# A change to a kernel

A Trainium2 kernel in raw Bass. Each change is traced through the code before it is run; then its result is given, and at the end why.

## The inputs

From the reference program:

~~~python
D_MODEL = 1024
BATCH = 1
SEQ = 512
DEPTH = 1
DEC_BATCH = 1
DEC_SEQ = 512
PAST_LEN = 128
GRID_W = 64
POOL_WINDOWS = (2, 4, 8, 16)
POOL_GROUP = 128
POOL_WIDTH = POOL_GROUP * len(POOL_WINDOWS)
N_HEADS = 8
N_KV_HEADS = 2
HEAD_DIM = 64
Q_WIDTH = N_HEADS * HEAD_DIM
KV_WIDTH = N_KV_HEADS * HEAD_DIM
ROPE_THETA = 10000.0
Q_BLOCK = 128
IN_WIDTH = POOL_WIDTH + Q_WIDTH + 2 * KV_WIDTH + 2 * D_MODEL
N_KEYS = 128
N_EXPERTS = N_KEYS * N_KEYS
PEER_HEADS = 8
PEER_QDIM = 256
PEER_HALF = PEER_QDIM // 2
PEER_TOPK = 16
TOKEN_CHUNK = 128
EPS = 1e-6
kernel_name = "hybrid_pool_gqa_peer_encoder"
_drawn_inputs = setup_inputs
def setup_inputs(seed: int = 0) -> dict:
    key = jax.random.key(seed)
    ks = jax.random.split(key, 17)
    f32 = jnp.float32
    nrm = lambda k, shape: jax.random.normal(k, shape, f32)
    return {
        "x_prompt": nrm(ks[0], (BATCH, SEQ, D_MODEL)),
        "x_sample": nrm(ks[1], (DEC_BATCH, DEC_SEQ, D_MODEL)),
        "g_mix": 1.0 + 0.05 * nrm(ks[2], (DEPTH, D_MODEL)),
        "w_in": nrm(ks[3], (DEPTH, D_MODEL, IN_WIDTH)) * D_MODEL ** -0.5,
        "pool_w": nrm(ks[4], (DEPTH, len(POOL_WINDOWS), POOL_GROUP, POOL_GROUP)) * POOL_GROUP ** -0.5,
        "pool_scale": 1.0 + 0.1 * nrm(ks[5], (DEPTH, POOL_WIDTH)),
        "q_norm": 1.0 + 0.05 * nrm(ks[6], (DEPTH, HEAD_DIM)),
        "k_norm": 1.0 + 0.05 * nrm(ks[7], (DEPTH, HEAD_DIM)),
        "w_pool_out": nrm(ks[8], (DEPTH, POOL_WIDTH, D_MODEL)) * POOL_WIDTH ** -0.5,
        "w_attn_out": nrm(ks[9], (DEPTH, Q_WIDTH, D_MODEL)) * Q_WIDTH ** -0.5,
        "w_out": nrm(ks[10], (DEPTH, D_MODEL, D_MODEL)) * D_MODEL ** -0.5,
        "g_ffn": 1.0 + 0.05 * nrm(ks[11], (DEPTH, D_MODEL)),
        "w_query": nrm(ks[12], (DEPTH, D_MODEL, PEER_HEADS * PEER_QDIM)) * D_MODEL ** -0.5,
        "sub_keys": nrm(ks[13], (DEPTH, PEER_HEADS, 2, N_KEYS, PEER_HALF)) * PEER_HALF ** -0.5,
        "expert_u": nrm(ks[14], (DEPTH, N_EXPERTS, D_MODEL)) * D_MODEL ** -0.5,
        "expert_v": nrm(ks[15], (DEPTH, N_EXPERTS, D_MODEL)) * 0.25,
        "g_final": 1.0 + 0.05 * nrm(ks[16], (D_MODEL,)),
    }
def setup_inputs(seed=0):
    import zlib
    import numpy as np
    out = dict(_drawn_inputs(seed))
    spreads = {}
    factors = {'q_norm': 8.0, 'k_norm': 8.0}
    for name, (base, spread) in spreads.items():
        noise = np.random.default_rng([zlib.crc32(name.encode()), seed]).standard_normal(out[name].shape)
        drawn = base * np.exp(spread * noise) if base else spread * noise
        out[name] = __import__('jax').numpy.asarray(drawn.astype(out[name].dtype))
    for name, factor in factors.items():
        out[name] = (out[name] * factor).astype(out[name].dtype)
    return out
~~~

## The kernel

This version passes the check below. Parts that the changes do not touch are left out, as marked.

~~~python
from contextlib import ExitStack
import concourse.bass as bass
from concourse import mybir
ALU = mybir.AluOpType
ACT = mybir.ActivationFunctionType
AX = mybir.AxisListType
F32 = mybir.dt.float32
U32 = mybir.dt.uint32
P = 128
BATCHES = 2
T = 512
D = 1024
TT = T // P
KD = D // P
WINDOWS = (2, 4, 8, 16)
GROUPS = len(WINDOWS)
HEADS, KV_HEADS, HD = 8, 2, 64
PAIRS = HEADS // KV_HEADS
POOL_W, Q_W, KV_W = GROUPS * P, HEADS * HD, KV_HEADS * HD
# ... lines 20 to 23 left out
PEER_HEADS, N_KEYS, TOPK = 8, 128, 16
HALVES = 2 * PEER_HEADS
EPS = 1e-6
CHUNK = 256
LOWEST = -3.0e38
CAND_RUNS = []
CAND = 0
# ... lines 31 to 37 left out
EDGE = 8
BAND_W = 3 * P + 2 * EDGE
BANKS = 6
WSLOTS = 4
RING = 8
BODY = 2 * RING
# ... lines 44 to 50 stand in the diff
    for k in range(KD):
        yield (b, "hT", k), None
    for c in range(2):
# ... lines 54 to 86 left out
    for k in range(KD):
        yield (b, "h2T", k), None
    for c in range(HALVES // 2):
        for hp in (2 * c, 2 * c + 1):
# ... lines 91 to 96 stand in the diff
        JOB[_job] = len(JOB)
        if _chunk is not None:
            if _chunk not in LAST_JOB:
                CHUNKS.append(_chunk)
            LAST_JOB[_chunk] = _job
# ... lines 102 to 108 stand in the diff
    with ctx:
        def sb(name, shape, dt=F32):
            return ctx.enter_context(nc.sbuf_tensor(name, shape, dt))
        def sem(name):
            return ctx.enter_context(nc.semaphore(name))
        def sems(name, n):
            return [sem(f"{name}{i}") for i in range(n)]
        banks = [ctx.enter_context(nc.psum_tensor(f"bank{i}", [P, 512], F32)) for i in range(BANKS)]
        o_banks = [ctx.enter_context(nc.psum_tensor(f"o_bank{i}", [P, PAIRS, P], F32)) for i in range(2)]
        wslot = sb("wslot", [P, WSLOTS, KD * CHUNK])
        keys_sb = sb("keys_sb", [P, WSLOTS, 2 * N_KEYS])
        region_a = sb("region_a", [P, TT * D])
        region_b = sb("region_b", [P, TT * D])
# ... lines 122 to 136 stand in the diff
        qk_norm_sb = sb("qk_norm_sb", [P, 2, HD])
        g_row = sb("g_row", [P, D])
        idx = sb("idx", [P, BATCHES, TT * SLOTS], U32)
        idx_now = sb("idx_now", [P, 2, RING], U32)
        gate = sb("gate", [P, BATCHES, TT, SLOTS])
        dots = sb("dots", [P, TT * SLOTS])
        dots_now = sb("dots_now", [P, BODY])
        stat = sb("stat", [P, 3, TT])
# ... lines 145 to 148 left out
        xa = region_b[:, :].rearrange("p (t d) -> p t d", t=TT)
        hT = region_a[:, :].rearrange("p (k t) -> p k t", k=KD)
        gate_pool = region_b[:, :].rearrange("p (k t) -> p k t", k=KD)
# ... lines 152 to 165 stand in the diff
        probsT = region_s[:, 3 * T:5 * T].rearrange("p (a s) -> p a s", a=2)
        peer_q = region_s[:, 0:2 * T].rearrange("p (a t) -> p a t", a=2)
        score = region_s[:, 2 * T:6 * T].rearrange("p (a t n) -> p a t n", a=4, t=TT)
# ... lines 169 to 173 left out
        best_at = scratch(TT * HALVES * TOPK // 2).bitcast(mybir.dt.uint16).rearrange(
            "p (t a k) -> p t a k", t=TT, a=HALVES)
        sel_f = scratch(HALVES * TOPK).rearrange("p (a k) -> p a k", a=HALVES)
# ... lines 177 to 182 stand in the diff
        keys_loaded = sems("keys_loaded", WSLOTS)
        x_loaded = sems("x_loaded", TT)
        res_loaded = sem("res_loaded")
        first_loaded, consts_loaded = sem("first_loaded"), sem("consts_loaded")
        g_loaded = sem("g_loaded")
        act_step, dve_step = sem("act_step"), sem("dve_step")
        std_ready = sem("std_ready")
        xr_ready = sem("xr_ready")
        head_sq_ready, head_std_ready, roped = sem("head_sq_ready"), sem("head_std_ready"), sem("roped")
        pool_merged = sem("pool_merged")
        max_ready, exp_ready, probs_ready = sem("max_ready"), sem("exp_ready"), sem("probs_ready")
        merged_ready, x1_ready = sem("merged_ready"), sem("x1_ready")
        std2_ready, h2_ready = sem("std2_ready"), sem("h2_ready")
        halves_done = sem("halves_done")
        top_ready, top_exp = sem("top_ready"), sem("top_exp")
        idx_ready = sem("idx_ready")
        row_landed = sems("row_landed", RING)
# ... lines 200 to 205 stand in the diff
            eng.wait_ge(bank_filled[n % BANKS], n // BANKS + 1)
            return banks[n % BANKS]
        def moved(eng, *job):
            n = JOB[job]
            eng.wait_ge(bank_freed[n % BANKS], n // BANKS + 1)
        def frees(*job):
            return bank_freed[JOB[job] % BANKS]
        block = ctx.enter_context(nc.Block())
        @block.sync
        def _(sp):
# ... lines 216 to 229 left out
            for b in range(BATCHES):
                if b:
                    load_x(b)
                for n, chunk in enumerate(chunk_order(b)):
# ... lines 234 to 253 left out
                    else:
                        w = w_out if name == "out" else w_query
                        src = w[:, c * CHUNK:(c + 1) * CHUNK].rearrange("(k p) n -> p k n", p=P)
                        dst = dst.rearrange("p (k n) -> p k n", k=KD)
                    sp.dma_start(dst, src).then_inc(w_loaded[m % WSLOTS], 16)
                    if name == "query":
                        sp.dma_start(keys_sb[:, m % WSLOTS, :],
                                     keysT[:, c * 2 * N_KEYS:(c + 1) * 2 * N_KEYS]).then_inc(
                                         keys_loaded[m % WSLOTS], 16)
                    if b == 0 and n == 3:
                        sp.dma_start(rope[:], rope_c).then_inc(consts_loaded, 16)
                        sp.dma_start(qk_norm_sb[:, 0, :], q_norm.partition_broadcast(P)).then_inc(consts_loaded, 16)
                        sp.dma_start(qk_norm_sb[:, 1, :], k_norm.partition_broadcast(P)).then_inc(consts_loaded, 16)
                        sp.dma_start(band[:], band_c).then_inc(consts_loaded, 16)
                        sp.dma_start(pool_w_sb[:], pool_w.rearrange("g c d -> c g d")).then_inc(consts_loaded, 16)
                        sp.dma_start(pool_scale_sb[:], pool_scale).then_inc(consts_loaded, 16)
                        sp.dma_start(iota[:], iota_c).then_inc(consts_loaded, 16)
                        sp.dma_start(g_row[:], g_ffn.partition_broadcast(P)).then_inc(g_loaded, 16)
                    if name == "out" and c == 1:
# ... lines 273 to 278 stand in the diff
            count = 0
            for n in range(m % WSLOTS, m + 1, WSLOTS):
                count += 2 if CHUNKS[n][1] == "attn_out" else 1
            eng.wait_ge(w_loaded[m % WSLOTS], 16 * count)
            return m % WSLOTS
        @block.tensor
        def _(pe):
            def fill(*job):
                n = JOB[job]
                if n >= BANKS:
                    pe.wait_ge(bank_freed[n % BANKS], n // BANKS)
                return banks[n % BANKS]
            def done(ins, *job):
                ins.then_inc(bank_filled[JOB[job] % BANKS], 1)
            def turned(job, src):
                bank = fill(*job)
                for t in range(TT):
                    ins = nc.tensor.transpose(bank[:, t * P:(t + 1) * P], src(t), ident[:])
                done(ins, *job)
            def token_major(job, chunk, lhs, tp):
                slot = chunk_landed(pe, chunk)
                w = wslot[:, slot, :].rearrange("p (k n) -> p k n", k=KD)
                bank = fill(*job)
# ... lines 302 to 317 left out
            for b in range(BATCHES):
# ... lines 319 to 412 left out
                pe.wait_ge(merged_ready, KD * (b + 1))
                for c in range(D // CHUNK):
                    for tp in range(2):
# ... lines 416 to 422 stand in the diff
                    for hp in (2 * c, 2 * c + 1):
                        feature_major((b, "query", hp), (b, "query", c), h2T, hp % 2 * P, KD)
# ... lines 425 to 427 left out
                    for hp in (2 * c, 2 * c + 1):
                        moved(pe, b, "query", hp)
                        bank = fill(b, "keys", hp)
                        for t in range(TT):
                            ins = nc.tensor.matmul(bank[:, t * P:(t + 1) * P],
                                                   peer_q[:, hp % 2, t * P:(t + 1) * P],
# ... lines 434 to 439 stand in the diff
            def link(ins):
                n_act[0] += 1
                ins.then_inc(act_step, 1)
                act.wait_ge(act_step, n_act[0])
            def move(dst, job, func=ACT.Identity, scale=1.0, view=None):
                bank = filled(act, *job)
                src = bank[:] if view is None else view(bank)
                nc.scalar.activation(dst, src, func, scale=scale).then_inc(frees(*job), 1)
            def norm1(b):
                if b:
                    act.wait_ge(idx_ready, TT * b)
                for t in range(TT):
                    act.wait_ge(x_loaded[t], 16 * (b + 1))
                    link(nc.scalar.activation(junk, xa[:, t, :], ACT.Square, accum_out=stat[:, 0, t:t + 1]))
                nc.scalar.activation(stat[:, 0, :], stat[:, 0, :], ACT.Sqrt, bias=eps[:],
                                     scale=1.0 / D).then_inc(std_ready, 1)
            def projections(b):
# ... lines 457 to 460 left out
                pair = lambda bank: bank[:].rearrange("p (t n) -> p t n", t=2)
# ... lines 462 to 509 left out
            def norm2(b):
                for t in range(TT):
                    act.wait_ge(x1_ready, b * 8 + 8)
                    link(nc.scalar.activation(junk, x1s[b][:, t, :], ACT.Square, accum_out=stat[:, 1, t:t + 1]))
                nc.scalar.activation(stat[:, 1, :], stat[:, 1, :], ACT.Sqrt, bias=eps[:],
                                     scale=1.0 / D).then_inc(std2_ready, 1)
            def queries(b):
                for k in range(KD):
                    move(h2T[:, k, :], (b, "h2T", k))
                for c in range(HALVES // 2):
                    for hp in (2 * c, 2 * c + 1):
                        move(peer_q[:, hp % 2, :], (b, "query", hp))
                    for hp in (2 * c, 2 * c + 1):
                        if hp >= 4:
                            act.wait_ge(halves_done, b * HALVES + hp - 3)
                        move(score[:, hp % 4, :, :], (b, "keys", hp),
                             view=lambda bank: bank[:].rearrange("p (t n) -> p t n", t=TT))
            def gate_exp(b, t):
                act.wait_ge(top_ready, b * TT + t + 1)
# ... lines 529 to 538 stand in the diff
                act.wait_ge(y_ready, b * TT + t + 1)
                act.dma_start(ys[b][0, t * P:(t + 1) * P, :], x1s[b][:, t, :]).then_inc(y_stored, 16)
            act.wait_ge(dve_step, 1)
            norm1(0)
# ... lines 543 to 546 left out
            queries(0)
            for t in range(TT):
                gate_exp(0, t)
# ... lines 550 to 564 stand in the diff
        @block.gpsimd
# ... lines 566 to 573 stand in the diff
                                n0 = i * BODY + base + t * SLOTS + half * RING
                                pool.wait_ge(rows_used, n0 + 1)
                                pool.sem_inc(slot_ok, 1)
                                nc.gpsimd.tensor_copy(
                                    idx_now[:, half, :],
                                    idx[:, b, bass.ds(i * BODY + t * SLOTS + half * RING, RING)]).then_inc(idx_staged, 1)
                                pool.wait_ge(idx_staged, (i * 2 + half + 1) + (base + t * SLOTS) // RING)
                                for r in range(RING):
                                    pool.wait_ge(rows_used, n0 + r + 1)
                                    pool.sem_inc(slot_ok, 1)
                                    nc.gpsimd.indirect_dma_start(
                                        ring[:, r, :], None, table,
                                        bass.IndirectOffsetOnAxis(ap=idx_now[:, half, r:r + 1], axis=0)).then_inc(row_landed[r], 16)
        @block.vector
        def _(dve):
            n_dve = [0]
            def step(ins):
                n_dve[0] += 1
                ins.then_inc(dve_step, 1)
            def sync():
                dve.wait_ge(dve_step, n_dve[0])
            def link(ins):
                step(ins)
                sync()
            def norm1(b):
                dve.wait_ge(std_ready, b + 1)
                link(nc.vector.reciprocal(stat[:, 0, :], stat[:, 0, :]))
                for t in range(TT):
                    nc.vector.tensor_scalar(xa[:, t, :], xa[:, t, :], stat[:, 0, t:t + 1], None,
                                            ALU.mult).then_inc(xr_ready, 1)
# ... lines 604 to 641 left out
            def pool_out(b):
                for d in range(KD):
                    bank = filled(dve, b, "pool_out", d)
                    nc.vector.tensor_tensor(merged[:, d, :], gate_pool[:, d, :], bank[:],
                                            ALU.mult).then_inc(frees(b, "pool_out", d), 1)
# ... lines 647 to 660 left out
            def attention(b, first, last):
                if first == 0:
                    row_max(b, 0)
                for i in range(first, last):
                    if i + 1 < n_att:
                        row_max(b, i + 1)
                    normalise(b, i)
            def attn_out(b, first, last):
                for d in range(first, last):
                    moved(dve, b, "gate_attn", d)
                    bank = filled(dve, b, "attn_out", d)
                    g = gate_attn[:, d % 2, :]
                    nc.vector.tensor_tensor(g, g, bank[:], ALU.mult).then_inc(frees(b, "attn_out", d), 1)
                    moved(dve, b, "attn_out", d)
                    nc.vector.tensor_tensor(merged[:, d, :], merged[:, d, :], g, ALU.add).then_inc(merged_ready, 1)
            def out(b):
                dve.wait_ge(res_loaded, 16 * (b + 1))
                for c in range(D // CHUNK):
                    for tp in range(2):
                        bank = filled(dve, b, "out", c, tp)
                        x = x1s[b][:, 2 * tp:2 * tp + 2, c * CHUNK:(c + 1) * CHUNK]
                        ins = nc.vector.tensor_tensor(x, x, bank[:].rearrange("p (t n) -> p t n", t=2), ALU.add)
                        ins.then_inc(frees(b, "out", c, tp), 1)
                for c in range(D // CHUNK):
                    for tp in range(2):
                        moved(dve, b, "out", c, tp)
                dve.sem_inc(x1_ready, 8)
            def norm2(b):
                if b == 0:
                    dve.wait_ge(g_loaded, 16)
# ... lines 691 to 698 stand in the diff
                for t in range(TT):
                    step(nc.vector.max(best[:, t, hp, 0:8], s[:, t, :]))
# ... lines 701 to 710 left out
                for t in range(TT):
                    ins = nc.vector.max_index(best_at[:, t, hp, 8:16], best[:, t, hp, 8:16], s[:, t, :])
                ins.then_inc(halves_done, 1)
            def candidates(out, first, second):
                for a, rows, cols, off in CAND_RUNS:
                    dst = out[:, :, off:off + rows * cols]
# ... lines 717 to 726 left out
            def merge(b, t):
# ... lines 728 to 756 left out
                found = sel_f[:, PEER_HEADS:, :]
                link(nc.vector.tensor_copy(pos, pos_i))
# ... lines 759 to 765 stand in the diff
                nc.vector.tensor_copy(idx[:, b, t * SLOTS:(t + 1) * SLOTS].rearrange("p (h k) -> p h k", k=TOPK),
                                      found).then_inc(idx_ready, 1)
                link(nc.vector.tensor_copy(cand[:, :, 0:1], top[:, :, 0:1]))
                nc.vector.tensor_tensor(top, top, cand[:, :, 0:1].to_broadcast([P, PEER_HEADS, TOPK]),
                                        ALU.subtract).then_inc(top_ready, 1)
                dve.wait_ge(top_exp, b * TT + t + 1)
# ... lines 772 to 803 stand in the diff
                link(nc.vector.reciprocal(stat[:, 2, t:t + 1], stat[:, 2, t:t + 1]))
                nc.vector.scalar_tensor_tensor(out=x1s[b][:, t, :], in0=x1s[b][:, t, :], scalar=stat[:, 2, t:t + 1],
                                               in1=g_row[:], op0=ALU.mult, op1=ALU.mult).then_inc(y_ready, 1)
            step(nc.vector.memset(eps[:], EPS))
            dve.sem_inc(rows_used, RING)
# ... lines 809 to 813 left out
            out(0)
            norm2(0)
# ... lines 816 to 844 stand in the diff
    s, t = np.arange(T)[:, None], np.arange(T)[None, :]
    for g, w in enumerate(WINDOWS):
        lo, hi = np.clip(t - w // 2, 0, T), np.clip(t + w - w // 2, 0, T)
        m = ((s >= lo) & (s < hi)) / (hi - lo).astype(np.float32) - (s == t)
        for kind, tile in enumerate((0, 1, TT - 1)):
# ... lines 850 to 856 left out
    for axis, pos in enumerate((tok // GRID_W, tok % GRID_W)):
        ang = pos.astype(np.float32)[:, :, None] * inv.astype(np.float32)
# ... lines 859 to 865 stand in the diff
    import numpy as np
    import concourse.bacc as bacc
# ... lines 868 to 870 left out
    arrays = {
        "x_prompt": a["x_prompt"], "x_sample": a["x_sample"], "w_in": a["w_in"][0], "pool_w": a["pool_w"][0],
        "w_pool_out": a["w_pool_out"][0], "w_attn_out": a["w_attn_out"][0], "w_out": a["w_out"][0],
# ... lines 874 to 879 stand in the diff
    }
    nc = bacc.Bacc("TRN2", target_bir_lowering=False, num_devices=1)
# ... lines 882 to 891 left out
~~~

## The check

Each version is built for the chip and then run in the instruction-level simulator with its race detector on. The run must end, and the outputs must be finite and agree with the reference within bounds. A version can fail by a data race, a semaphore race, a deadlock, NaN or inf, wrong values, a read of memory that it has not written, or a refusal by the build. The simulator fills memory that was never written with NaN and refuses most reads of bytes that still belong to an earlier tile.

## Change 1, to the kernel above

~~~diff
--- before.py
+++ after.py
@@ -44,7 +44,19 @@
 SUB = 2 * BODY
 SLOTS = PEER_HEADS * TOPK
 SUBS = SLOTS // SUB
-PHASE = TT * SLOTS
+GATHERED = (TT, 1)
+DENSE = TT - GATHERED[1]
+DENSE_T = DENSE * P
+PHASE_START = {(0, 0): 0, (0, 1): GATHERED[0] * SLOTS, (1, 0): 2 * GATHERED[0] * SLOTS,
+               (1, 1): (2 * GATHERED[0] + GATHERED[1]) * SLOTS}
+BLOCK = 32
+BLOCKS = DENSE_T // BLOCK
+OH_RING = 8
+COLS_BESIDE = {(0, 1): 6, (1, 0): 4, (1, 1): 4}
+COLS_START = {(0, 1): 0}
+COLS_START[(1, 0)] = COLS_START[(0, 1)] + GATHERED[0] * SUBS * COLS_BESIDE[(0, 1)]
+COLS_START[(1, 1)] = COLS_START[(1, 0)] + GATHERED[1] * SUBS * COLS_BESIDE[(1, 0)]
+assert COLS_START[(1, 1)] + GATHERED[1] * SUBS * COLS_BESIDE[(1, 1)] == N_KEYS
 def attention_steps():
     return [(t, j, half) for t in range(TT) for j in range(PAIRS) for half in range(KV_HEADS)]
 def jobs_of(b):
@@ -91,6 +103,8 @@
             yield (b, "query", hp), (b, "query", c)
         for hp in (2 * c, 2 * c + 1):
             yield (b, "keys", hp), (b, "query", c)
+    for t in range(GATHERED[b], TT):
+        yield (b, "chosen", t), None
 JOB, CHUNKS, LAST_JOB = {}, [], {}
 for _b in range(BATCHES):
     for _job, _chunk in jobs_of(_b):
@@ -102,7 +116,7 @@
 def chunk_order(b):
     return [c for c in CHUNKS if c[0] == b]
 def encoder_kernel(nc, x_prompt, x_sample, w_in, pool_w, w_pool_out, w_attn_out, w_out, w_query,
-                   keysT, expert_u, expert_v, g_mix, pool_scale, q_norm, k_norm, g_ffn, g_final,
+                   keysT, expert_u, expert_v, expert_uT, g_mix, pool_scale, q_norm, k_norm, g_ffn, g_final,
                    ident_c, band_c, rope_c, iota_c, y_prompt, y_sample):
     xs, ys = (x_prompt, x_sample), (y_prompt, y_sample)
     ctx = ExitStack()
@@ -122,15 +136,14 @@
         region_c = sb("region_c", [P, TT * D])
         h2 = sb("h2", [P, TT, D])
         ring = sb("ring", [P, RING, D])
-        region_p = sb("region_p", [P, TT * POOL_W])
-        region_m = sb("region_m", [P, GROUPS * T])
+        region_p = sb("region_p", [P, TT * POOL_W + GROUPS * T])
         region_q = sb("region_q", [P, TT * QKV_W + 2 * QK_HEADS * HD])
         region_s = sb("region_s", [P, 6 * T])
         gate_attn = sb("gate_attn", [P, 2, T])
         ident = sb("ident", [P, P])
         band = sb("band", [P, GROUPS, BAND_W])
         rope = sb("rope", [P, TT, 2, HD])
-        iota = sb("iota", [P, CAND])
+        iota = sb("iota", [P, P])
         pool_w_sb = sb("pool_w_sb", [P, GROUPS, P])
         g_mix_sb = sb("g_mix_sb", [P, KD])
         pool_scale_sb = sb("pool_scale_sb", [P, GROUPS])
@@ -152,14 +165,16 @@
         merged = gate_pool
         h2T = gate_pool
         x1s = [r[:, :].rearrange("p (t d) -> p t d", t=TT) for r in (region_c, region_a)]
-        pool_in = region_p[:, :].rearrange("p (t c) -> p t c", t=TT)
-        attnT = region_p[:, :].rearrange("p (j t) -> p j t", j=PAIRS)
-        pooledT = region_m[:, :].rearrange("p (g t) -> p g t", g=GROUPS)
-        qT = region_m[:, :].rearrange("p (j t) -> p j t", j=PAIRS)
+        region_p0, region_p1 = region_p[:, 0:TT * POOL_W], region_p[:, TT * POOL_W:]
+        pool_in = region_p0.rearrange("p (t c) -> p t c", t=TT)
+        attnT = region_p0.rearrange("p (j t) -> p j t", j=PAIRS)
+        pooledT = region_p1.rearrange("p (g t) -> p g t", g=GROUPS)
+        qT = region_p1.rearrange("p (j t) -> p j t", j=PAIRS)
         qkv = region_q[:, 0:TT * QKV_W].rearrange("p (t n) -> p t n", t=TT)
         rope1 = region_q[:, TT * QKV_W:TT * QKV_W + QK_HEADS * HD]
         rope2 = region_q[:, TT * QKV_W + QK_HEADS * HD:]
         junk = region_q[:, 0:D]
+        h2_to_turn = [h2, region_q[:, 0:TT * D].rearrange("p (t d) -> p t d", t=TT)]
         mixedT = region_s[:, 0:GROUPS * T].rearrange("p (g t) -> p g t", g=GROUPS)
         kT = region_s[:, 0:T]
         probs = region_s[:, T:3 * T].rearrange("p (a s) -> p a s", a=2)
@@ -177,6 +192,21 @@
         cand = scratch(PEER_HEADS * CAND).rearrange("p (h n) -> p h n", h=PEER_HEADS)
         cand_id = scratch(PEER_HEADS * CAND).rearrange("p (h n) -> p h n", h=PEER_HEADS)
         match = scratch(TOPK * CAND)
+        chosen = region_s[:, 0:3 * DENSE_T].rearrange("p (a t) -> p a t", a=3)
+        parts = region_s[:, 3 * DENSE_T:5 * DENSE_T].rearrange("p (t a n) -> p t a n", t=DENSE, a=2)
+        part_u = region_s[:, 5 * DENSE_T:5 * DENSE_T + SLOTS].bitcast(U32)
+        one_hot_i = keys_sb[:, :, :].rearrange("p a (b n) -> p (a b) n", n=P)
+        one_hot_j = gate_attn[:, :, :].rearrange("p a (b n) -> p (a b) n", n=P)
+        blocks = [region_q[:, 0:N_KEYS * BLOCK], region_p[:, 0:N_KEYS * BLOCK]]
+        weight_dram = nc.dram_tensor("expert_weights", (P, BLOCKS, N_KEYS, BLOCK), F32, kind="Internal").ap()
+        u_cols = [wslot[:, n, 0:D].rearrange("p (k i) -> p k i", k=KD) for n in range(2)]
+        v_cols = [wslot[:, 2 + n, 0:D] for n in range(2)]
+        UNIT = 3 * DENSE_T
+        weights_in = [region_s[:, n * UNIT:(n + 1) * UNIT] for n in range(2)]
+        hidden = [region_q[:, n * DENSE_T:(n + 1) * DENSE_T] for n in range(2)]
+        dense_out = banks
+        dense_in = [o[:, :, :].rearrange("p a b -> p (a b)")
+                    for o in o_banks]
         bank_filled, bank_freed = sems("bank_filled", BANKS), sems("bank_freed", BANKS)
         o_filled, o_freed = sems("o_filled", 2), sems("o_freed", 2)
         w_loaded = sems("w_loaded", WSLOTS)
@@ -200,6 +230,13 @@
         rows_used = sem("rows_used")
         idx_staged, slot_ok = sem("idx_staged"), sem("slot_ok")
         dots_saved, gelu_ready = sem("dots_saved"), sem("gelu_ready")
+        parts_ready, one_hot_ready, one_hot_used = sem("parts_ready"), sem("one_hot_ready"), sem("one_hot_used")
+        block_filled, block_freed = sems("block_filled", 2), sems("block_freed", 2)
+        block_moved, block_stored = sem("block_moved"), sems("block_stored", 2)
+        u_loaded, v_loaded, weights_loaded = sems("u_loaded", 2), sems("v_loaded", 2), sems("weights_loaded", 2)
+        col_filled, col_moved = sem("col_filled"), sem("col_moved")
+        hidden_ready, col_added = sem("hidden_ready"), sem("col_added")
+        dense_added = sem("dense_added")
         std3_ready, y_ready, y_stored = sem("std3_ready"), sem("y_ready"), sem("y_stored")
         def filled(eng, *job):
             n = JOB[job]
@@ -273,6 +310,47 @@
                         load_residual(b)
             sp.wait_ge(h2_ready, BATCHES * TT)
             sp.dma_start(g_row[:], g_final.partition_broadcast(P)).then_inc(g_loaded, 16)
+            for n in range(BLOCKS):
+                sp.wait_ge(block_moved, 8 * (n + 1))
+                sp.dma_start(weight_dram[:, n, :, :].rearrange("i j t -> i (j t)"),
+                             blocks[n % 2]).then_inc(block_stored[n % 2], 16)
+            for n in range(2):
+                sp.wait_ge(block_stored[n], 16 * BLOCKS // 2)
+            def load_column(j, q, waits):
+                if waits:
+                    sp.wait_ge(col_filled, j - 1)
+                sp.dma_start(u_cols[q].rearrange("p k i -> p (k i)").unsqueeze(1),
+                             expert_uT[:, bass.ds(j, 1), :]).then_inc(u_loaded[q], 16)
+                if waits:
+                    sp.wait_ge(col_added, j + 1)
+                sp.dma_start(v_cols[q].unsqueeze(1),
+                             expert_v.rearrange("(i j) d -> i j d", j=N_KEYS)[:, bass.ds(j, 1), :]).then_inc(
+                                 v_loaded[q], 16)
+            def load_weights(j, cols, u, waits):
+                if waits:
+                    sp.wait_ge(hidden_ready, j - cols)
+                sp.dma_start(weights_in[u][:, 0:cols * DENSE_T].rearrange("p (b j t) -> p b j t", j=cols, t=BLOCK),
+                             weight_dram[:, :, bass.ds(j, cols), :]).then_inc(weights_loaded[u], 16)
+            first = True
+            for key in COLS_BESIDE:
+                cols = COLS_BESIDE[key] // 2
+                count = GATHERED[key[0]] * SUBS
+                j0 = COLS_START[key]
+                def both(base, waits, waits_w):
+                    for u in range(2):
+                        load_weights(base + u * cols, cols, u, waits_w)
+                        for c in range(cols):
+                            q = (u * cols + c) % 2
+                            load_column(base + u * cols + c, q, waits or u * cols + c >= 2)
+                if first:
+                    both(j0, False, False)
+                    with sp.Fori(1, count) as i:
+                        both(i * (2 * cols) + j0, True, True)
+                else:
+                    sp.wait_ge(hidden_ready, j0)
+                    with sp.Fori(0, count) as i:
+                        both(i * (2 * cols) + j0, True, True)
+                first = False
         FIRST_ALL, CONSTS_ALL = 2 * 16, 7 * 16
         def chunk_landed(eng, chunk):
             m = CHUNKS.index(chunk)
@@ -416,7 +494,7 @@
                         token_major((b, "out", c, tp), (b, "out", c), merged, tp)
                 pe.wait_ge(h2_ready, TT * (b + 1))
                 for k in range(KD):
-                    turned((b, "h2T", k), lambda t: h2[:, t, k * P:(k + 1) * P])
+                    turned((b, "h2T", k), lambda t: h2_to_turn[b][:, t, k * P:(k + 1) * P])
                 for k in range(KD):
                     moved(pe, b, "h2T", k)
                 for c in range(HALVES // 2):
@@ -434,6 +512,57 @@
                                                    keys_sb[:, m % WSLOTS, hp % 2 * N_KEYS:(hp % 2 + 1) * N_KEYS],
                                                    start=True, stop=True)
                         done(ins, b, "keys", hp)
+            b = 1
+            for t in range(GATHERED[b], TT):
+                pe.wait_ge(parts_ready, t - GATHERED[b] + 1)
+                bank = fill(b, "chosen", t)
+                for a, src in enumerate((parts[:, t - GATHERED[b], 0, :], parts[:, t - GATHERED[b], 1, :],
+                                         gate[:, b, t, :])):
+                    ins = nc.tensor.transpose(bank[:, a * P:(a + 1) * P], src, ident[:])
+                done(ins, b, "chosen", t)
+            pe.sem_inc(one_hot_used, OH_RING)
+            pe.sem_inc(col_added, 2)
+            with pe.Fori(0, DENSE_T // OH_RING) as i:
+                for r in range(OH_RING):
+                    pe.wait_ge(one_hot_ready, i * OH_RING + r + 1)
+                    if r % 4 == 0:
+                        pe.wait_ge(block_freed[r // 4], i + 1)
+                    ins = nc.tensor.matmul(dense_in[r // 4][:, r % 4 * P:(r % 4 + 1) * P], one_hot_i[:, r, :],
+                                           one_hot_j[:, r, :], start=True, stop=True)
+                    ins.then_inc(one_hot_used, 1)
+                    if r % 4 == 3:
+                        pe.sem_inc(block_filled[r // 4], 1)
+            def take_column(j, q, turn):
+                pe.wait_ge(u_loaded[q], turn * 16)
+                if isinstance(j, int) and j < 2:
+                    for n in range(2):
+                        pe.wait_ge(block_freed[n], DENSE_T // OH_RING + 1)
+                else:
+                    pe.wait_ge(col_moved, j - 1)
+                for k in range(KD):
+                    ins = nc.tensor.matmul(dense_in[q][:, 0:DENSE_T], u_cols[q][:, k, :],
+                                           h2T[:, k, T - DENSE_T:T], start=(k == 0), stop=(k == KD - 1))
+                ins.then_inc(col_filled, 1)
+            def add_column(j, q, turn, start=False, stop=False):
+                pe.wait_ge(v_loaded[q], turn * 16)
+                pe.wait_ge(hidden_ready, j + 1)
+                for t in range(DENSE):
+                    for n in range(2):
+                        ins = nc.tensor.matmul(dense_out[2 * t + n][:], hidden[q][:, t * P:(t + 1) * P],
+                                               v_cols[q][:, n * 512:(n + 1) * 512], start=start, stop=stop,
+                                               skip_group_check=True)
+                ins.then_inc(col_added, 1)
+            take_column(0, 0, 1)
+            take_column(1, 1, 1)
+            for t in range(GATHERED[b], TT):
+                moved(pe, b, "chosen", t)
+            add_column(0, 0, 1, start=True)
+            with pe.Fori(0, (N_KEYS - 2) // 2) as i:
+                take_column(i * 2 + 2, 0, i + 2)
+                add_column(i * 2 + 1, 1, i + 1)
+                take_column(i * 2 + 3, 1, i + 2)
+                add_column(i * 2 + 2, 0, i + 2)
+            add_column(N_KEYS - 1, 1, N_KEYS // 2, stop=True)
         @block.scalar
         def _(act):
             n_act = [0]
@@ -529,10 +658,42 @@
                 g = gate[:, b, t, :]
                 nc.scalar.activation(g, g, ACT.Exp).then_inc(top_exp, 1)
             def gelu(b):
-                act.wait_ge(dots_saved, (b + 1) * PHASE // BODY)
-                nc.scalar.activation(dots[:], dots[:], ACT.Gelu).then_inc(gelu_ready, 1)
+                act.wait_ge(dots_saved, sum(GATHERED[:b + 1]) * SLOTS // BODY)
+                d = dots[:, 0:GATHERED[b] * SLOTS]
+                nc.scalar.activation(d, d, ACT.Gelu).then_inc(gelu_ready, 1)
+            def store_weights():
+                for t in range(GATHERED[1], TT):
+                    c = chosen[:, :, (t - GATHERED[1]) * P:(t - GATHERED[1] + 1) * P]
+                    move(c, (1, "chosen", t), view=lambda bank: bank[:, 0:3 * P].rearrange("p (a t) -> p a t", a=3))
+                for n in range(2):
+                    act.sem_inc(block_freed[n], 1)
+                def pair(turn, stored):
+                    for n in range(2):
+                        if stored is not None:
+                            act.wait_ge(block_stored[n], stored)
+                        dst = blocks[n].rearrange("p (j t) -> p t j", t=BLOCK)
+                        for q in range(BLOCK // 4):
+                            act.wait_ge(block_filled[q % 2], turn + (n * BLOCK // 8 + q // 2 + 1))
+                            nc.scalar.activation(dst[:, 4 * q:4 * q + 4, :],
+                                                 dense_in[q % 2].rearrange("p (t j) -> p t j", t=4),
+                                                 ACT.Identity).then_inc(block_freed[q % 2], 1)
+                            act.wait_ge(block_freed[q % 2], turn + (n * BLOCK // 8 + q // 2 + 2))
+                            act.sem_inc(block_moved, 1)
+                pair(0, None)
+                with act.Fori(1, BLOCKS // 2) as i:
+                    pair(i * (2 * BLOCK // 8), i * 16)
+            def hidden_columns(first, count):
+                with act.Fori(0, count // 2) as i:
+                    for q in range(2):
+                        j = i * 2 + (first + q)
+                        act.wait_ge(col_filled, j + 1)
+                        act.wait_ge(col_added, j + 1)
+                        nc.scalar.activation(hidden[q], dense_in[q][:, 0:DENSE_T], ACT.Gelu).then_inc(col_moved, 1)
             def finish(b, t):
-                act.wait_ge(rows_used, RING + (2 * b + 1) * PHASE + (t + 1) * SLOTS)
+                if t < GATHERED[b]:
+                    act.wait_ge(rows_used, RING + PHASE_START[b, 1] + (t + 1) * SLOTS)
+                else:
+                    act.wait_ge(dense_added, t - GATHERED[b] + 1)
                 link(nc.scalar.activation(junk, x1s[b][:, t, :], ACT.Square, accum_out=stat[:, 2, t:t + 1]))
                 nc.scalar.activation(stat[:, 2, t:t + 1], stat[:, 2, t:t + 1], ACT.Sqrt, bias=eps[:],
                                      scale=1.0 / D).then_inc(std3_ready, 1)
@@ -550,15 +711,21 @@
             norm1(1)
             projections(1)
             attention(1)
-            gelu(0)
             gates(1)
             norm2(1)
             queries(1)
             for t in range(TT):
                 gate_exp(1, t)
+            store_weights()
+            gelu(0)
+            for n in range(2):
+                act.wait_ge(block_stored[n], 16 * BLOCKS // 2)
+            hidden_columns(0, COLS_START[1, 0])
             for t in range(TT):
                 finish(0, t)
+            hidden_columns(COLS_START[1, 0], COLS_START[1, 1] - COLS_START[1, 0])
             gelu(1)
+            hidden_columns(COLS_START[1, 1], N_KEYS - COLS_START[1, 1])
             for t in range(TT):
                 finish(1, t)
             act.wait_ge(y_stored, 16 * BATCHES * TT)
@@ -566,8 +733,8 @@
         def _(pool):
             for b in range(BATCHES):
                 for phase, table in enumerate((expert_u, expert_v)):
-                    base = (2 * b + phase) * PHASE
-                    for t in range(TT):
+                    base = PHASE_START[b, phase]
+                    for t in range(GATHERED[b]):
                         pool.wait_ge(idx_ready, b * TT + t + 1)
                         with pool.Fori(0, SLOTS // BODY) as i:
                             for half in range(2):
@@ -691,8 +858,13 @@
                 dve.wait_ge(std2_ready, b + 1)
                 link(nc.vector.reciprocal(stat[:, 1, :], stat[:, 1, :]))
                 for t in range(TT):
-                    nc.vector.scalar_tensor_tensor(out=h2[:, t, :], in0=x1s[b][:, t, :], scalar=stat[:, 1, t:t + 1],
-                                                   in1=g_row[:], op0=ALU.mult, op1=ALU.mult).then_inc(h2_ready, 1)
+                    nc.vector.scalar_tensor_tensor(out=h2_to_turn[b][:, t, :], in0=x1s[b][:, t, :],
+                                                   scalar=stat[:, 1, t:t + 1], in1=g_row[:], op0=ALU.mult,
+                                                   op1=ALU.mult).then_inc(h2_ready, 1)
+                if b:
+                    dve.wait_ge(h2_ready, TT * (b + 1))
+                    for t in range(GATHERED[b]):
+                        link(nc.vector.tensor_copy(h2[:, t, :], h2_to_turn[b][:, t, :]))
             def top_halves(b, hp):
                 moved(dve, b, "keys", hp)
                 s = score[:, hp % 4]
@@ -759,7 +931,7 @@
                 for h in range(PEER_HEADS):
                     hit = match.rearrange("p (k n) -> p k n", n=CAND)
                     link(nc.vector.tensor_tensor(hit, pos[:, h, :].unsqueeze(2).to_broadcast([P, TOPK, CAND]),
-                                                 iota[:].unsqueeze(1).to_broadcast([P, TOPK, CAND]), ALU.is_equal))
+                                                 iota[:, 0:CAND].unsqueeze(1).to_broadcast([P, TOPK, CAND]), ALU.is_equal))
                     link(nc.vector.tensor_tensor(hit, hit, cand_id[:, h:h + 1, :].to_broadcast([P, TOPK, CAND]),
                                                  ALU.mult))
                     link(nc.vector.tensor_reduce(found[:, h, :], hit, AX.X, ALU.add))
@@ -772,32 +944,82 @@
                 link(nc.vector.tensor_reduce(cand[:, :, 0], top, AX.X, ALU.add))
                 link(nc.vector.reciprocal(cand[:, :, 0], cand[:, :, 0]))
                 link(nc.vector.tensor_tensor(top, top, cand[:, :, 0:1].to_broadcast([P, PEER_HEADS, TOPK]), ALU.mult))
-            def dot_rows(b, t, sub):
-                base = 2 * b * PHASE + t * SLOTS + sub * SUB
-                with dve.Fori(0, SUB // BODY) as i:
-                    for s in range(BODY):
-                        r = s % RING
-                        dve.wait_ge(row_landed[r], (i * 2 + (base // RING + s // RING + 1)) * 16)
-                        nc.vector.tensor_tensor_reduce(ring[:, r, :], ring[:, r, :], h2[:, t, :], 1.0, 0.0, ALU.mult,
-                                                       ALU.add, dots_now[:, s:s + 1]).then_inc(rows_used, 1)
-                    dve.wait_ge(rows_used, i * BODY + (RING + base + BODY))
-                    nc.vector.tensor_copy(dots[:, bass.ds(i * BODY + (t * SLOTS + sub * SUB), BODY)],
-                                          dots_now[:]).then_inc(dots_saved, 1)
-                    dve.wait_ge(dots_saved, i + ((b * PHASE + t * SLOTS + sub * SUB) // BODY + 1))
+            def weigh_column(j, cols, u, c):
+                q = (u * cols + c) % 2
+                dve.wait_ge(col_moved, j + 1)
+                w = weights_in[u][:, 0:cols * DENSE_T].rearrange("p (b j t) -> p b j t", j=cols, t=BLOCK)
+                h = hidden[q].rearrange("p (b t) -> p b t", t=BLOCK)
+                nc.vector.tensor_tensor(h, h, w[:, :, c, :], ALU.mult).then_inc(hidden_ready, 1)
+            def rows_and_columns(b, phase, t, i, take_row, first=0):
+                start = PHASE_START[b, phase] + t * SLOTS + first * SUB
+                beside = COLS_BESIDE.get((b, phase), 0)
+                for s in range(SUB):
+                    r = s % RING
+                    dve.wait_ge(row_landed[r], (i * (SUB // RING) + (start // RING + s // RING + 1)) * 16)
+                    take_row(i, s, r, start)
+                    if beside and (s + 1) * beside // SUB > s * beside // SUB:
+                        n = s * beside // SUB
+                        cols = beside // 2
+                        j = i * beside + (COLS_START[b, phase] + t * SUBS * beside + n)
+                        if n % cols == 0:
+                            before = UNITS_BEFORE[b, phase] + t * SUBS
+                            dve.wait_ge(weights_loaded[n // cols], (i + (before + 1)) * 16)
+                        weigh_column(j, cols, n // cols, n % cols)
+            UNITS_BEFORE = {(0, 1): 0, (1, 0): GATHERED[0] * SUBS,
+                            (1, 1): GATHERED[0] * SUBS + GATHERED[1] * SUBS}
+            def dot_rows(b, t, first, count):
+                dots_before = b * GATHERED[0] * SLOTS // BODY + (t * SLOTS + first * SUB) // BODY
+                def take(i, s, r, start):
+                    nc.vector.tensor_tensor_reduce(ring[:, r, :], ring[:, r, :], h2[:, t, :], 1.0, 0.0, ALU.mult,
+                                                   ALU.add, dots_now[:, s % BODY:s % BODY + 1]).then_inc(rows_used, 1)
+                    if s % BODY == BODY - 1:
+                        dve.wait_ge(rows_used, i * SUB + (RING + start + s + 1))
+                        at0 = t * SLOTS + first * SUB + s + 1 - BODY
+                        nc.vector.tensor_copy(dots[:, bass.ds(i * SUB + at0, BODY)],
+                                              dots_now[:]).then_inc(dots_saved, 1)
+                        dve.wait_ge(dots_saved, i * (SUB // BODY) + (dots_before + s // BODY + 1))
+                with dve.Fori(0, count) as i:
+                    rows_and_columns(b, 0, t, i, take, first)
             def weigh(b):
                 dve.wait_ge(gelu_ready, b + 1)
-                link(nc.vector.tensor_tensor(dots[:], dots[:], gate[:, b].rearrange("p t n -> p (t n)"), ALU.mult))
-            def add_rows(b, t, sub):
-                base = (2 * b + 1) * PHASE + t * SLOTS + sub * SUB
-                with dve.Fori(0, SUB // BODY) as i:
-                    for s in range(BODY):
-                        r = s % RING
-                        dve.wait_ge(row_landed[r], (i * 2 + (base // RING + s // RING + 1)) * 16)
-                        dve.wait_ge(rows_used, i * BODY + (RING + base + s))
-                        nc.vector.scalar_tensor_tensor(
-                            out=x1s[b][:, t, :], in0=ring[:, r, :],
-                            scalar=dots[:, bass.ds(i * BODY + (t * SLOTS + sub * SUB + s), 1)],
-                            in1=x1s[b][:, t, :], op0=ALU.mult, op1=ALU.add).then_inc(rows_used, 1)
+                n = GATHERED[b]
+                d = dots[:, 0:n * SLOTS]
+                link(nc.vector.tensor_tensor(d, d, gate[:, b, 0:n].rearrange("p t n -> p (t n)"), ALU.mult))
+            def add_rows(b, t):
+                def take(i, s, r, start):
+                    dve.wait_ge(rows_used, i * SUB + (RING + start + s))
+                    nc.vector.scalar_tensor_tensor(
+                        out=x1s[b][:, t, :], in0=ring[:, r, :],
+                        scalar=dots[:, bass.ds(i * SUB + (t * SLOTS + s), 1)],
+                        in1=x1s[b][:, t, :], op0=ALU.mult, op1=ALU.add).then_inc(rows_used, 1)
+                with dve.Fori(0, SUBS) as i:
+                    rows_and_columns(b, 1, t, i, take)
+            def split_ids(t):
+                ids = idx[:, 1, t * SLOTS:(t + 1) * SLOTS]
+                for a, (op, imm) in enumerate(((ALU.logical_shift_right, 7), (ALU.bitwise_and, N_KEYS - 1))):
+                    link(nc.vector.tensor_scalar(part_u, ids, imm, None, op))
+                    link(nc.vector.tensor_copy(parts[:, t - GATHERED[1], a, :], part_u))
+                dve.sem_inc(parts_ready, 1)
+            def one_hots(block):
+                if block == 0:
+                    for t in range(GATHERED[1], TT):
+                        moved(dve, 1, "chosen", t)
+                with dve.Fori(0, BLOCK // OH_RING) as i:
+                    for r in range(OH_RING):
+                        n = i * OH_RING + (block * BLOCK + r)
+                        col = bass.ds(n, 1)
+                        dve.wait_ge(one_hot_used, n + 1)
+                        nc.vector.tensor_scalar(one_hot_i[:, r, :], iota[:], chosen[:, 0, col], None, ALU.is_equal)
+                        nc.vector.tensor_scalar(one_hot_j[:, r, :], iota[:], chosen[:, 1, col], chosen[:, 2, col],
+                                                ALU.is_equal, ALU.mult).then_inc(one_hot_ready, 1)
+            def add_dense():
+                dve.wait_ge(col_added, N_KEYS + 2)
+                for t in range(GATHERED[1], TT):
+                    for n in range(2):
+                        x = x1s[1][:, t, n * 512:(n + 1) * 512]
+                        step(nc.vector.tensor_tensor(x, x, dense_out[2 * (t - GATHERED[1]) + n][:], ALU.add))
+                    sync()
+                    dve.sem_inc(dense_added, 1)
             def finish(b, t):
                 dve.wait_ge(g_loaded, 32)
                 dve.wait_ge(std3_ready, b * TT + t + 1)
@@ -816,29 +1038,35 @@
             for hp in range(HALVES):
                 top_halves(0, hp)
             merge(0, 0)
-            between_dots = ([lambda t=t: merge(0, t) for t in range(1, TT)]
-                            + [lambda: norm1(1), None, lambda: rotate(1), lambda: pool_out(1)]
-                            + [lambda i=i: attention(1, 4 * i, 4 * i + 4) for i in range(8)])
-            between_sums = ([None, lambda: (attn_out(1, 0, KD), out(1)), lambda: norm2(1)]
-                            + [lambda i=i: (top_halves(1, 2 * i), top_halves(1, 2 * i + 1)) for i in range(8)]
-                            + [lambda t=t: merge(1, t) for t in range(TT)])
+            between_dots = [
+                [lambda: merge(0, 1)], [lambda: merge(0, 2)], [lambda: merge(0, 3), lambda: norm1(1)],
+                [lambda: rotate(1)], [lambda: pool_out(1)],
+                *[[lambda i=i: attention(1, 8 * i, 8 * i + 8)] for i in range(4)],
+                [lambda: attn_out(1, 0, KD), lambda: out(1)], [lambda: norm2(1)],
+                *[[lambda i=i, h=h: top_halves(1, 4 * i + h) for h in range(4)] for i in range(4)],
+                [lambda t=t: merge(1, t) for t in range(TT)],
+            ]
             for n in range(TT * SUBS):
-                dot_rows(0, n // SUBS, n % SUBS)
-                if n < len(between_dots) and between_dots[n]:
-                    between_dots[n]()
+                dot_rows(0, n // SUBS, n % SUBS, 1)
+                for piece in between_dots[n]:
+                    piece()
+            for t in range(GATHERED[1], TT):
+                split_ids(t)
+            for block in range(BLOCKS):
+                one_hots(block)
             weigh(0)
-            for n in range(TT * SUBS):
-                add_rows(0, n // SUBS, n % SUBS)
-                if n < len(between_sums) and between_sums[n]:
-                    between_sums[n]()
+            for t in range(TT):
+                add_rows(0, t)
             for t in range(TT):
                 finish(0, t)
-            for n in range(TT * SUBS):
-                dot_rows(1, n // SUBS, n % SUBS)
+            for t in range(GATHERED[1]):
+                dot_rows(1, t, 0, SUBS)
             weigh(1)
-            for t in range(TT):
-                for sub in range(SUBS):
-                    add_rows(1, t, sub)
+            for t in range(GATHERED[1]):
+                add_rows(1, t)
+                finish(1, t)
+            add_dense()
+            for t in range(GATHERED[1], TT):
                 finish(1, t)
 def shape_constants(np):
     band = np.zeros((P, GROUPS, BAND_W), np.float32)
@@ -859,7 +1087,7 @@
         rope[:, :, 0, axis] = np.cos(ang)[:, :, None]
         rope[:, :, 1, axis, 0] = -np.sin(ang)
         rope[:, :, 1, axis, 1] = np.sin(ang)
-    iota = np.broadcast_to(np.arange(CAND, dtype=np.float32), (P, CAND))
+    iota = np.broadcast_to(np.arange(P, dtype=np.float32), (P, P))
     return {"ident_c": np.eye(P, dtype=np.float32), "band_c": band,
             "rope_c": rope.reshape(P, TT, 2, HD), "iota_c": np.ascontiguousarray(iota)}
 def kernel(**inputs):
@@ -874,6 +1102,7 @@
         "w_query": a["w_query"][0],
         "keysT": a["sub_keys"][0].reshape(HALVES * N_KEYS, P).T,
         "expert_u": a["expert_u"][0], "expert_v": a["expert_v"][0],
+        "expert_uT": a["expert_u"][0].reshape(N_KEYS, N_KEYS, KD, P).transpose(3, 1, 2, 0).reshape(P, N_KEYS, D),
         "g_mix": columns(a["g_mix"][0], KD), "pool_scale": columns(a["pool_scale"][0], GROUPS),
         "q_norm": a["q_norm"][0], "k_norm": a["k_norm"][0], "g_ffn": a["g_ffn"][0], "g_final": a["g_final"],
         **shape_constants(np),
~~~

### Trace

1. Hunks in order.
   - Constants: `PHASE` becomes `PHASE_START`; `DENSE`=3, `DENSE_T`=384, `BLOCKS`=12, `OH_RING`=8; the columns start at 0, 96 and 112.
   - Jobs: three `(1,"chosen",t)` jobs. New input `expert_uT`.
   - Buffers: `region_m` merges into `region_p`; `iota` widens to 128; `h2_to_turn[1]` lies in `region_q`.
   - Views: `chosen`, `parts`, `part_u`, `weights_in` in `region_s`; one-hots in `keys_sb` and `gate_attn`; `blocks` in `region_q` and `region_p`; `hidden` in `region_q`; columns in `wslot`; `dense_in` = the two `o_banks`; `dense_out` = `banks`. DRAM scratch `weight_dram`. About 25 semaphores.
   - SP: block stores, then column and weight loads. PE: transposes of chosen ids, one-hot matmuls, dense columns.
   - ACT: `store_weights`, `hidden_columns`, a new `finish` wait. Pool: fewer gathers for b=1.
   - DVE: `norm2` copy, `weigh_column`, `rows_and_columns`, `split_ids`, `one_hots`, `add_dense`, new order of work. Host: iota and `expert_uT`.

2. Constants. SUB=32 and SUBS=4. 4·4·6=96, 1·4·4=16 and 16 again give 128, so the assert holds. `PHASE_START` is 0, 512, 1024, 1152. `between_dots` has 3+2+4+2+4+1=16 entries, which is TT·SUBS. Closed.

3. Space. `region_q` is 4·768+2·640=4352 columns; `blocks[0]` and `h2_to_turn[1]` need 4096. `region_p` is 2048+2048=4096, exactly `blocks[1]`. `weights_in` ends at 2304 of 3072. The growth is only `iota`, under 512 bytes. The printed tensors in bytes: wslot 32768, keys 4096, three regions 49152, h2 16384, ring 32768, region_p 16384, region_q 17408, region_s 12288, gate_attn 4096, ident 512, band 6400, rope 2048, iota 512, pool_w 2048, norms 512, g_row 4096, idx 4096, idx_now 64, gate 4096, dots 2048, and small ones near 200. The sum is near 211,980 of about 212,800. Lines 145 to 148 are left out, so this cannot be finished; nothing printed exceeds the limit.

4. `norm2(1)` runs at n=10, t=2. Does its copy into `h2[:, 0, :]` damage running dot products? `range(GATHERED[1])` is t=0 only, whose products ended at n=3 with `rows_used` waits. `h2_to_turn[1]` overwrites `region_q` after `out(1)`, when the PE reads of attention are over. Closed.

5. `split_ids` and the transposes. `parts` spans 1152:1920 and `part_u` 1920:2048, all in old `score`, finished after the b=1 merges. `link` follows each write and `dve.sem_inc(parts_ready, 1)` comes after it. `chosen` is written by ACT after the transposes, from 384 columns of a bank. Who read 0:1152 before? PE for `peer_q`, before the keys results that DVE waited on. Closed.

6. One-hot ring. DVE waits `one_hot_used` ≥ n+1 with 8 given at the start. For n=8, one matmul must be complete: slot 0. For n=383, 376 must be complete. The PE trips are 48. The product over slots of (i==id>>7) and (j==id&127)·gate is the intended table. Closed.

7. Handover of `dense_in` to ACT. The lines are `ins.then_inc(one_hot_used, 1)` and then `if r % 4 == 3: pe.sem_inc(block_filled[r // 4], 1)`. At i=0, r=3 the matmul into columns 384:512 of bank 0 signals `one_hot_used` on completion. The following `sem_inc` is a separate sequencer increment, and no PE wait on `one_hot_used` stands between them. The Trainium skill's PSUM page says that the sequencer waits only for earlier instructions to be dispatched, so such an increment can fire while the matmul is in flight. ACT waits only `block_filled[q % 2]` ≥ 1 and reads all 512 columns.

   Does another wait cover it? ACT never waits on `one_hot_used`. DVE's `one_hot_ready` only shows that operands were written. On ACT the same construction is guarded: `act.wait_ge(block_freed[q % 2], ...)` precedes `act.sem_inc(block_moved, 1)`; `dve.sem_inc(dense_added, 1)` follows `sync()`. On PE the guard is missing, so the bank write and the ACT read are unordered. This stands as a finding, provided `sem_inc` carries no drain, which the printed lines do not show.

8. Counts of the block chain. At n=0, q=7 ACT waits `block_freed[1]` ≥ 0+0+3+2=5: one initial plus four moves. The last pair has turn 40, and n=1, q=7 gives 40+4+5=49, which is also the PE wait `DENSE_T // OH_RING + 1`. SP waits 8 `block_moved` per block. Each store semaphore ends at 6·16=96. No deadlock here.

9. Column loads. For j=2, SP waits `col_filled` ≥ 1 and `col_added` ≥ 3, so column 0 is multiplied and added. Weights for j=6, u=0 wait `hidden_ready` ≥ 3, the end of columns 0..2. At the key change SP waits `hidden_ready` ≥ 96. DVE weighs column 95 from `col_moved` ≥ 96, which needs only `take_column(95)`, issued before PE blocks on `u_loaded` for 96. No cycle. At j=127, PE's last `add_column` gives `col_added`=130, matching `N_KEYS + 2`.

10. Lifetime of `hidden`. The lines are `hidden = [region_q[:, n * DENSE_T:(n + 1) * DENSE_T] ...]`, columns 0:768, and `junk = region_q[:, 0:D]`, columns 0:1024. Is `junk` written while `hidden` is live? ACT runs `hidden_columns(0, 96)` and then `finish(0, 0)`.

    For j=95 the GELU writes `hidden[1]`, columns 384:768. ACT then waits `rows_used` ≥ 8+512+128=648, the rows of t=0, while column 95 belongs to the last chunk of t=3. `col_filled` ≥ 96 and `col_added` ≥ 96 put only columns up to 93 behind. SP's load of column 95 waited on col_filled 94, so PE is far into t=3, and rows of t=0 are already used.

    So the wait is met at once, and `nc.scalar.activation(junk, x1s[b][:, t, :], ACT.Square, ...)` writes 0:1024.

    DVE must still execute `nc.vector.tensor_tensor(h, h, w[:, :, c, :], ALU.mult)` for column 95, released by `col_moved` ≥ 96, and PE must read `hidden[1]` in `add_column(95)` after that. For column 94, PE's read of `hidden[0]` may also be pending. Does anything order ACT behind those? `finish` has no wait on `hidden_ready` or `col_added`. The read and write of 384:768 by DVE and the read by PE are unordered with the ACT write.

11. Does it hold on every schedule? PE cannot add column 95 before `take_column(96)`, whose `u_loaded` comes after `hidden_ready` ≥ 96 and a DMA. ACT needs none of that for `finish(0, 0)`. The overlap is structural, and overwritten `hidden` would also put squares into the dense sum.

12. The end has the same shape. After column 127 ACT enters `finish(1, 0)` with a wait of `rows_used` ≥ 8+1152+128. The last row's increment precedes `weigh_column(127)` in `rows_and_columns`, so the `junk` write is unordered with that multiply and with `add_column(127)`.

13. Weighing. No count leads to a deadlock, and each new view has a writer before its first read. Two places lack order. The first met is PE's bare `sem_inc` on `block_filled` against ACT's read of `dense_in`, during the first dense block. The more certain is `junk` over `hidden` in `region_q` at `finish(0, 0)`. Both are unordered accesses to the same memory, and wrong values would only follow from them. The forecast is a data race.

Verdict before the run: it fails with a data race (chance of passing: 4 in 100).

### Result

The version failed with a data race.

~~~text
PsumBankConflict: PSUM bank conflict (core 0): Activation READ(o_bank0) and the earlier PE WRITE(o_bank0) both use PSUM bank 6, partitions 0-31, and nothing orders them: the earlier instruction is PE instruction #2189 and engine Activation is only synchronized with PE instructions through #2185.
Prior Instruction I-3443 :  PE Matmult wait:S[one_hot_ready]>=R[PE_tmp_3440] out=[dt.float32@o_bank0_set+384:[[512, 128], [1, 128]]] in=[dt.float32@gate_attn_set+384:[[1024, 128], [1, 128]], dt.float32@keys_sb_set+384:[[1024, 128], [1, 128]]] start_tensor_calc=True stop_tensor_calc=True tile_size=(128, 128) tile_position=(0, 0)  update:S[one_hot_used]++1
Current Instruction I-4432 : ACT Activation wait:S[block_filled0]>=1 out=[dt.float32@region_q_set:[[4352, 128], [1, 4], [32, 128]]] in=[dt.float32@o_bank0_set:[[512, 128], [1, 512]], 0, 1, 0] func=ActivationFunctionType.Identity  update:S[block_freed0]++1
~~~

## Trying a fix

Step 7 found this fault: Activation I-4432 waits only `block_filled0` ≥ 1 and reads o_bank0, while PE I-3443, instruction #2189 at offset 384, updates `one_hot_used`. A PE wait must precede the bare increment. The `junk` overlap in steps 10 to 12 also needs disjoint columns for `hidden`.

~~~diff
--- before.py
+++ after.py
@@ -204,5 +204,5 @@
         UNIT = 3 * DENSE_T
         weights_in = [region_s[:, n * UNIT:(n + 1) * UNIT] for n in range(2)]
-        hidden = [region_q[:, n * DENSE_T:(n + 1) * DENSE_T] for n in range(2)]
+        hidden = [region_q[:, D + n * DENSE_T:D + (n + 1) * DENSE_T] for n in range(2)]
         dense_out = banks
         dense_in = [o[:, :, :].rearrange("p a b -> p (a b)")
@@ -532,4 +532,5 @@
                     ins.then_inc(one_hot_used, 1)
                     if r % 4 == 3:
+                        pe.wait_ge(one_hot_used, i * OH_RING + (OH_RING + r + 1))
                         pe.sem_inc(block_filled[r // 4], 1)
             def take_column(j, q, turn):
~~~

With 8 initial counts, the new waits need 12 and 16 in the first trip, exactly the completed matmuls of each bank; later trips add 8. PE itself makes every counted increment, so no cycle arises. `hidden` moves to columns 1024:1792 of 4352, clear of `junk` at 0:1024 and ordered after the block stores. The remaining risk is an unseen race or numerical fault in the dense phase, which the first failure stopped short of; the printed counts otherwise close. Chance of passing: 82 in 100.

The patched version passed the check.

The run confirms that the wait on `one_hot_used` orders the bank handover; the patched version was not run on a chip. The patch cures the fault; PE now waits after every fourth matmul until it completes. `ins.then_inc(block_filled[r // 4], 1)` is another place to mend, if DVE's slot count is rebuilt. Moving `hidden` was not tested alone and is not proven.

## Why change 1 failed

The deciding rule is in the Trainium skill's PSUM page: semaphore operations run on the sequencer, which waits only for dispatch of earlier engine instructions, so the increment must sit on the producing matmul or a later one, sit on or follow a drain behind it, or follow a wait for its completion. A chip is harmed too: the same page says a TensorE write and a ScalarE read in one bank and quadrant at the same time raise `PSUM_COLLISION`, and the read mostly returns wrong data. Before the change, `done(ins, ...)` put `bank_filled` on the last matmul or transpose of each job.

The trace in hindsight. The forecast was right, by the true cause: step 7 decided it. The result settles its proviso that `sem_inc` might carry a drain: the checker sees no such order.

Step 5 is false in "Who read 0:1152 before? PE for `peer_q`": `peer_q` is 0:1024, and 1024:1152 was `score`, read by DVE before `parts_ready`. Step 9 is false in "needs only `take_column(95)`": ACT also waits `col_added` ≥ 96, columns 0 to 93, issued earlier, so no cycle follows.

Steps 10 to 12, `junk` over `hidden`, recount correctly, but no run showed that fault. The patched version lacks it: `hidden` lies in columns 1024:1792 of `region_q`, beside `junk`. Step 1's "About 25 semaphores" is too high: the hunk adds 21.

To carry over. When a change hands a buffer, such as a PSUM bank, from one engine to another, check that the semaphore the reader waits on is incremented by the last writing instruction itself or a later compute instruction of its engine, on or after a drain behind it, or after a wait for its completion, and not by a bare `sem_inc` with none of these before it.
